# A change to a kernel

A Trainium2 kernel in raw Bass. Each change is traced through the code before it is run; then its result is given, and at the end why.

## The inputs

From the reference program:

~~~python
D_MODEL = 1024
BATCH = 1
SEQ = 256
DEPTH = 2
D_FF = 2816
FFN_RES_SCALE = 0.5
RMS_EPS = 1e-6
PLE_DIM = 256
QBLK = 128
A_HEADS = 8
A_KV_HEADS = 2
A_GROUP = A_HEADS // A_KV_HEADS
A_HEAD_DIM = 64
WINDOW = 128
B_HEADS = 8
B_Q_LORA = 256
B_KV_LORA = 128
B_NOPE_DIM = 64
B_ROPE_DIM = 32
B_V_DIM = 64
ROPE_THETA = 10000.0
C_HEADS = 16
C_HEAD_DIM = 64
FORGET_BIAS_CENTER = 3.0
N_EVEN = (DEPTH + 1) // 2
N_ODD = DEPTH // 2
EVEN_IN_SPLITS = (A_HEADS * A_HEAD_DIM, A_KV_HEADS * A_HEAD_DIM, A_KV_HEADS * A_HEAD_DIM, B_Q_LORA, B_KV_LORA, B_ROPE_DIM)
EVEN_IN_DIM = A_HEADS * A_HEAD_DIM + 2 * A_KV_HEADS * A_HEAD_DIM + B_Q_LORA + B_KV_LORA + B_ROPE_DIM
EVEN_MIX_DIM = A_HEADS * A_HEAD_DIM + B_HEADS * B_V_DIM
ODD_MIX_DIM = C_HEADS * C_HEAD_DIM
ODD_IN_DIM = 3 * ODD_MIX_DIM + C_HEADS
DEPTH_2 = 1
N_MEM = 256
EPS = 1e-6
NEG = -1e30
MOBA_HEADS = 8
MOBA_HD = 64
MOBA_WIDTH = MOBA_HEADS * MOBA_HD
MOBA_BLOCK = 256
MOBA_TOPK = 3
Q_CHUNK = 128
GMLP_GROUPS = 8
def setup_inputs(seed=0):
    out = dict(first_inputs(seed))
    for name, value in second_inputs(seed + 1).items():
        if name != "x":
            out[name + "_2"] = value
    return out
def setup_inputs(seed=0):
    import zlib
    import numpy as np
    out = dict(_drawn_inputs(seed))
    spreads = {}
    factors = {'ple_norm': 2.811,
     'ev_sinks': 3.7,
     'ev_cq_norm': 4.412,
     'ev_ckv_norm': 3.123,
     'norm_mix_g_2': 4.866,
     'gmlp_norm_g_2': 8.0,
     'norm_xa_g_2': 8.0,
     'norm_mem_g_2': 8.0,
     'norm_ffn_g_2': 30.88,
     'final_g_2': 31.968}
    for name, (base, spread) in spreads.items():
        noise = np.random.default_rng([zlib.crc32(name.encode()), seed]).standard_normal(out[name].shape)
        drawn = base * np.exp(spread * noise) if base else spread * noise
        out[name] = __import__('jax').numpy.asarray(drawn.astype(out[name].dtype))
    for name, factor in factors.items():
        out[name] = (out[name] * factor).astype(out[name].dtype)
    return out
~~~

## The kernel

This version passes the check below. Parts that the changes do not touch are left out, as marked.

~~~python
from contextlib import ExitStack
import concourse.bass as bass
from concourse import mybir
import numpy as np
F32 = mybir.dt.float32
F32R = mybir.dt.float32r
U32 = mybir.dt.uint32
BF16 = mybir.dt.bfloat16
ACT = mybir.ActivationFunctionType
ALU = mybir.AluOpType
AX = mybir.AxisListType.X
P = 128
T, D = 256, 1024
NT, KC = T // P, D // P
BLK, UB = 512, 4
# ... lines 16 to 23 left out
HEADS_M, DM = 8, 64
G_GRP, G_W = 8, 512
HEADS_X, DX = 4, 128
HEADS_P, NKEYS, TOPK = 8, 128, 16
# ... lines 28 to 31 left out
EC = 4
RING = 3
# ... lines 34 to 87 left out
class Signal:
    def __init__(self, sem):
        self.sem, self.count, self.value, self.counted = sem, 0, {}, False
    def mark(self, *name):
        self.count += 1
        self.value[name] = self.count
        return self.sem, 1
    def also(self, *name):
        self.value[name] = self.count
# ... lines 97 to 105 left out
def build(nc, a, stop=None):
    with ExitStack() as ctx:
        def sb(name, cols, dt=F32):
            return ctx.enter_context(nc.sbuf_tensor(name, [P] + list(cols), dt))
        def sem(name):
            return ctx.enter_context(nc.semaphore(name))
        pe_done, act_done = Signal(sem("pe_done")), Signal(sem("act_done"))
        dve_done, pool_done = Signal(sem("dve_done")), Signal(sem("pool_done"))
        unit_loaded = [sem(f"unit_loaded{i}") for i in range(RING)]
        consts_loaded, more_consts_loaded, gains_loaded = sem("consts_loaded"), sem("more_consts_loaded"), sem("gains_loaded")
        x_loaded, x_begun = [sem(f"x_loaded{i}") for i in range(2)], sem("x_begun")
        chunk_loaded = [[sem(f"chunk_loaded{u}_{b}") for b in range(UB - 1)] + [unit_loaded[u]] for u in range(2)]
# ... lines 118 to 128 left out
        a_hi, a_lo = sb("a_hi", [EC, T], F32R), sb("a_lo", [EC, T], F32R)
# ... lines 130 to 138 left out
        bank = [ctx.enter_context(nc.psum_tensor(f"bank{b}", [P, BLK], F32)) for b in range(8)]
# ... lines 140 to 183 left out
        def load_unit(sp, u):
            if u - RING in plain:
                sp.wait_ge(*pe_done["used", u - RING])
            elif u >= RING:
                sp.wait_ge(*dve_done["w_lo", u - RING])
            size = P * UB * BLK
            sp.dma_start(raw[:, u % RING, :, :].rearrange("p b n -> p (b n)"),
                         a["w"][stored[u] * size:(stored[u] + 1) * size].rearrange("(p n) -> p n", p=P)).then_inc(unit_loaded[u % RING], 16)
        def split_hi(act, u):
            if u < N_UNITS and u not in plain:
                act.wait_ge(unit_loaded[u % RING], 16 * (u // RING + 1))
                if u >= RING:
                    act.wait_ge(*pe_done["used", u - RING])
                act.activation(w_hi[:, u % RING, :, :], raw[:, u % RING, :, :], ACT.Copy).then_inc(*act_done.mark("w_hi", u))
# ... lines 198 to 202 left out
        def load_by_chunks(sp, u, meanwhile=None):
            size = P * UB * BLK
            unit = a["w"][stored[u] * size:(stored[u] + 1) * size].rearrange("(p b n) -> p b n", p=P, b=UB)
            for b in range(UB):
                sp.dma_start(raw[:, u, b, :], unit[:, b, :]).then_inc(chunk_loaded[u][b], 16)
# ... lines 208 to 220 left out
        def take(pe, u):
            pe.wait_ge(*act_done["w_hi", u])
            pe.wait_ge(*dve_done["w_lo", u])
            return u % RING
        def product(pe, out, s, b, width, hi, lo, start, stop):
            pe.matmul(out, hi, w_hi[:, s, b, 0:width], start=start, stop=False)
            pe.matmul(out, hi, w_lo[:, s, b, 0:width], start=False, stop=False)
            return pe.matmul(out, lo, w_hi[:, s, b, 0:width], start=False, stop=stop)
# ... lines 229 to 241 left out
        def scalar_lift(act, key, k0, chunks, b, gain_of, hi):
            act.wait_ge(*pe_done["lift", key, k0])
            for k in range(k0, min(k0 + 2, chunks)):
                act.activation(hi[:, k, :], bank[b][:, (k - k0) * T:(k - k0 + 1) * T], ACT.Copy,
                               scale=gain_of(k) if gain_of else 1.0).then_inc(*act_done.mark("lift_hi", key, k))
# ... lines 247 to 271 left out
        def scalar_first(act):
            for k in range(UB):
                act.wait_ge(*pe_done["lift", "ffa0", k])
                act.activation(x_hi[:, k, :], first_lift(k), ACT.Copy,
                               scale=gain("ffa0", k)).then_inc(*act_done.mark("lift_hi", "ffa0", k))
# ... lines 277 to 300 left out
        def wait_first(pe, k):
# ... lines 302 to 304 left out
            pe.wait_ge(*act_done["w_hi", k // UB, k % UB])
            pe.wait_ge(*dve_done["w_lo", k // UB, k % UB])
# ... lines 307 to 339 left out
        def a_at(first=0):
            return (lambda k: a_hi[:, first + k, :]), (lambda k: a_lo[:, first + k, :])
# ... lines 342 to 344 left out
        def tensor_plain_unit(pe, u, operand, ks, pair, width, base, name):
            pe.wait_ge(unit_loaded[u % RING], 16 * (u // RING + 1))
            for t in range(NT):
# ... lines 348 to 350 left out
                last.then_inc(*pe_done.mark("block", *name, t))
            pe_done.also("used", u)
        def tensor_unit(pe, u, operand, chunks, ks, pair, width, base=0, ready=None, between=None, name=None):
            hi, lo = operand
            s = u % RING
            for t in range(NT):
                if t == 1 and between:
                    between()
                for k in ks:
                    if ready and t == 0:
                        ready(k)
                    last = product(pe, bank[pair[t]][:, 0:width], s, base + k - ks[0], width, hi(k)[:, t * P:(t + 1) * P],
                                   lo(k)[:, t * P:(t + 1) * P], k == 0, k == chunks - 1)
                last.then_inc(*pe_done.mark("unit", u, t))
                if name:
                    pe_done.also("block", *name, t)
            pe_done.also("used", u)
# ... lines 368 to 380 left out
        def tensor_begin(pe, u, att, i):
# ... lines 382 to 384 left out
            pe.wait_ge(*dve_done["o_lo", att, i])
            last = product(pe, bank[6 + t][:, :], u % RING, k, BLK, a_hi[:, k, t * P:(t + 1) * P], a_lo[:, k, t * P:(t + 1) * P],
                           k == 0, False)
            if k == UB - 1:
                last.then_inc(*pe_done.mark("unit", u, t))
# ... lines 390 to 397 left out
        def vector_to_h(dve, stage, n, begun=False):
            pair = ((6, 7) if begun else (4, 5), (0, 1))[n]
            for t in range(NT):
                dve.wait_ge(*pe_done["block", stage, n, t])
# ... lines 402 to 408 left out
        def tensor_up(pe, key, c, u, between=None, ready=None, meanwhile=None, free=None):
            for i in range(2):
                s = u + i if u + i < 2 else take(pe, u + i)
                for t in range(NT):
# ... lines 413 to 422 left out
                    last.then_inc(*pe_done.mark("unit", u + i, t))
# ... lines 424 to 436 left out
        def take_down(pe, key, c):
            take(pe, ffn_down(key, c))
            pe.wait_ge(*act_done["a_hi", key, c])
            pe.wait_ge(*dve_done["a_lo", key, c])
# ... lines 441 to 449 left out
        def tensor_ffn(pe, n, prev, hand):
# ... lines 451 to 453 left out
            for c in range(1, NFC):
                def free(t, c=c):
# ... lines 456 to 472 left out
        def scalar_ffn(act, n, prev, hand):
            def silu(c):
                for t in range(NT):
                    act.wait_ge(*pe_done["up", n, c, t])
                    act.activation(gated[:, 2 * (c % 2) + t, :], bank[gu(c)[t]][:, 0:FC], ACT.Silu,
                                   scale=rstd(t)).then_inc(*act_done.mark("silu", n, c, t))
            def hi(c):
                b = c % 2
                act.wait_ge(*pe_done["back", n, c])
                act.activation(a_hi[:, 2 * b:2 * b + 2, :].rearrange("p f t -> p (f t)"), bank[TR[b]][:, :],
                               ACT.Copy).then_inc(*act_done.mark("a_hi", n, c))
# ... lines 484 to 501 left out
        def vector_ffn(dve, n, prev, hand):
# ... lines 503 to 510 left out
            def lo(c):
                b = c % 2
                dve.wait_ge(*act_done["a_hi", n, c])
                to = a_lo[:, 2 * b:2 * b + 2, :].rearrange("p f t -> p (f t)")
                dve.tensor_tensor(to, bank[TR[b]][:, :], f32(a_hi[:, 2 * b:2 * b + 2, :].rearrange("p f t -> p (f t)")),
                                  ALU.subtract).then_inc(*dve_done.mark("a_lo", n, c))
# ... lines 517 to 562 left out
        def scalar_ple_start(act, l, prev):
            act.wait_ge(p_loaded, 16 * (l + 1))
            act.wait_ge(*pe_done["used", ffn_down(f"ffb{l}", NFC - 2)])
            act.activation(a_hi[:, 2:4, :], ple_in, ACT.Copy).then_inc(*act_done.mark("ple_a_hi", l))
            scalar_normed(act, f"ple{l}", 0, f"ple{l}", prev, PLE_BANKS)
        def scalar_ple(act, l, prev, hand):
            key, g0, p0 = f"ple{l}", first[f"ple_gate{l}"], first[f"ple_proj{l}"]
            def gate(n):
                for t in range(NT):
                    act.wait_ge(*pe_done["block", key, n, t])
                    act.activation(ple_gate[:, t, n * BLK:(n + 1) * BLK], bank[GATE_BANKS[n][t]][:, :], ACT.Sigmoid,
                                   scale=rstd(t)).then_inc(*act_done.mark("ple_gate", l, n, t))
# ... lines 575 to 588 left out
        def vector_ple(dve, l, hand):
            key, g0, p0 = f"ple{l}", first[f"ple_gate{l}"], first[f"ple_proj{l}"]
            def adds(n):
                for t in range(NT):
                    cols = slice(n * BLK, (n + 1) * BLK)
                    dve.wait_ge(*act_done["ple_gate", l, n, t])
                    dve.wait_ge(*pe_done["block", key, "proj", n, t])
# ... lines 596 to 610 left out
        def pool_ple(pool, l):
            pool.wait_ge(*dve_done["o_lo", ("B", "C1")[l], 7])
            pool.dma_start(ple_in, a[f"p{l}"]).then_inc(p_loaded, 16)
            pool_root(pool, f"ple{l}", 0)
        def tensor_turn(pe, key, src, rows, i, m, b, free=()):
            for signal, name in free:
                pe.wait_ge(*signal[name])
            for j in range(i, i + m):
                for t in range(NT):
                    at = (j - i) * T + t * P
                    last = transpose_to(pe, bank[b][0:rows, at:at + P], src(t, j))
            last.then_inc(*pe_done.mark("turn", key, i))
        def turned_out(e, by, key, i, places, b, scale):
            e.wait_ge(*pe_done["turn", key, i])
            for r0, r1, c0, c1, place in places:
                if by == 0:
                    last = e.activation(place, bank[b][r0:r1, c0:c1], ACT.Copy, scale=scale)
                else:
                    last = e.tensor_scalar(place, bank[b][r0:r1, c0:c1], scale, None, ALU.mult)
            last.then_inc(*(act_done, dve_done)[by].mark("turned", key, i))
# ... lines 631 to 638 left out
        def scale_out(e, t, psum, place, col=0):
# ... lines 640 to 649 left out
        class Attention:
# ... lines 651 to 661 left out
            def soft(self, s):
                nk = len(self.keys(self.steps[s][0])) * P
                src = self.sc[:, s % 2, 0:2 * nk] if self.bias else bank[s % 2][:, 0:2 * nk]
# ... lines 665 to 672 left out
            def tensor_step(self, pe, s):
                key = self.key
                if self.at(s):
                    n, h0 = self.steps[s]
                    nk, k0, b = len(self.keys(n)) * P, self.keys(n)[0] * P, s % 2
                    if s >= 2:
                        pe.wait_ge(*(dve_done["biased", key, s - 2] if self.bias else act_done["exp", key, s - 2]))
                    elif self.prev:
                        pe.wait_ge(*act_done["exp", self.prev, 6 + s])
                    for j in range(2):
                        last = pe.matmul(bank[b][:, j * nk:(j + 1) * nk], self.q(h0 + j, n), self.k(h0 + j)[:, k0:k0 + nk],
                                         start=True, stop=True)
                    last.then_inc(*pe_done.mark("scores", key, s))
                if self.at(s - 2):
                    r, m, b = s - 2, 2 * len(self.keys(self.steps[s - 2][0])), 2 + s % 2
                    if r >= 2:
                        pe.wait_ge(*act_done["weights", key, r - 2])
                    elif self.prev:
                        pe.wait_ge(*act_done["weights", self.prev, 6 + r])
                    pe.wait_ge(*dve_done["scaled", key, r])
                    for j in range(m):
                        last = transpose_to(pe, bank[b][:, j * P:(j + 1) * P], self.ex_at(r)[:, j * P:(j + 1) * P])
                    last.then_inc(*pe_done.mark("weights", key, r))
                if self.at(s - 3):
                    r = s - 3
                    rn, rh = self.steps[r]
                    tiles, b = self.keys(rn), 4 + r % 2
                    if r >= 2:
                        pe.wait_ge(*dve_done["o_lo", key, r - 2])
                    elif self.prev:
                        pe.wait_ge(*dve_done["o_lo", self.prev, 6 + r])
                    pe.wait_ge(*act_done["weights", key, r])
                    for j in range(2):
                        for i, tile in enumerate(tiles):
                            last = pe.matmul(
                                bank[b][:, (j if self.wide else 0) * P:(j + 1 if self.wide else 1) * P], self.v(rh + j, tile),
                                ext[:, r % 2, (j * len(tiles) + i) * P:(j * len(tiles) + i + 1) * P],
                                start=i == 0 and (self.wide or j == 0), stop=i == len(tiles) - 1 and (self.wide or j == 1))
                    last.then_inc(*pe_done.mark("values", key, r))
# ... lines 712 to 733 left out
            def vector_step(self, dve, s):
                key, sink = self.key, self.sink
                if self.at(s):
# ... lines 737 to 739 left out
                    if self.diagonal:
                        block = self.soft(s)[:, :, nk - P:nk]
# ... lines 742 to 777 left out
                if self.at(s - 4):
# ... lines 779 to 781 left out
                    last.then_inc(*dve_done.mark("o_lo", key, s - 4))
# ... lines 783 to 822 left out
        def tensor_even(pe, prev, hand):
# ... lines 824 to 854 left out
            pe.wait_ge(*act_done["turned", "qa", 0])
            pe.wait_ge(*dve_done["turned", "qa", 2])
            for s in range(N_CHAIN):
# ... lines 858 to 860 left out
                if 8 <= s < 12:
                    pe.wait_ge(*(act_done, dve_done)[s % 2]["turned", "kb", 2 * (s - 8)])
                att_b.tensor_step(pe, s - 8)
                att_a.tensor_step(pe, s)
                if s < 8:
                    src, name, i, b, _, _ = turn_latent(s)
                    signal = (act_done, dve_done)[s % 2]
                    if s == 0:
                        free = [(dve_done, ("rotated", "q")), (act_done, ("kv", 0))]
                    elif s == 1:
                        free = [(dve_done, ("kv", 0))]
                    else:
                        free = [(signal, ("turned", turn_latent(s - 2)[1], turn_latent(s - 2)[2]))]
                    if s == 4:
                        free += [(dve_done, ("k_rope",))]
                    tensor_turn(pe, name, src, WB, i, 2, b, free)
                if BEGIN <= s < BEGIN + 8:
                    if s == BEGIN:
                        pe.wait_ge(*act_done["turned", "kb", 4])
                        pe.wait_ge(*dve_done["turned", "kb", 6])
                    tensor_begin(pe, o0, "A", s - BEGIN)
            def ready(k):
                pe.wait_ge(*dve_done["o_lo", "B", k])
            pe.wait_ge(*dve_done["o_lo", "B", 7])
            tensor_to_h(pe, "mix0", o0, mixed_at(), KC, ready, hand, begun=True)
        def out_pin(e, n, t):
# ... lines 887 to 889 left out
            e.wait_ge(*pe_done["block", "ev", n, t])
# ... lines 891 to 896 left out
        def out_q(e, t, n):
            e.wait_ge(*pe_done["block", "q", n, t])
            scale_out(e, t, bank[((6, 7), (4, 5))[n][t]][:, 0:384], flat_qb[:, t, n * 384:(n + 1) * 384],
                      8).then_inc(*(act_done, dve_done)[t].mark("q", n))
        def out_kv(e, t, n):
            e.wait_ge(*pe_done["block", "kv", n, t])
# ... lines 903 to 909 left out
        def scalar_even(act, prev, hand):
# ... lines 911 to 928 left out
            turned_out(act, 0, "ka", 0, whole(kt_a, 0, 1), 2, 1.0)
# ... lines 930 to 933 left out
            turned_out(act, 0, "qa", 0, turn_qa(0), 0, DA ** -0.5)
# ... lines 935 to 937 left out
            for s in range(N_CHAIN):
                att_a.scalar_step(act, s)
                att_b.scalar_step(act, s - 8)
                if s < 8 and s % 2 == 0:
                    _, name, i, b, scale, dst = turn_latent(s)
                    turned_out(act, 0, name, i, whole(dst, i, 2, WB), b, scale)
# ... lines 944 to 946 left out
        def vector_even(dve, hand):
# ... lines 948 to 973 left out
            turned_out(dve, 1, "qa", 2, turn_qa(2), 3, DA ** -0.5)
# ... lines 975 to 984 left out
            for s in range(N_CHAIN):
                att_b.vector_step(dve, s - 8)
                att_a.vector_step(dve, s)
                if s < 8 and s % 2:
                    _, name, i, b, scale, dst = turn_latent(s)
                    turned_out(dve, 1, name, i, whole(dst, i, 2, WB), b, scale)
# ... lines 991 to 1000 left out
        WC, SC = DC + 2, DC ** -0.5
# ... lines 1002 to 1009 left out
        def attend_c(half):
            h0 = 8 * half
            return Attention(f"C{half}", 8, up_to, lambda hd, n: qt_c[0:WC, h0 + hd, n * P:(n + 1) * P],
                             lambda hd: kt_c[0:WC, h0 + hd, :], lambda hd, t: values_c[:, t, h0 + hd, :],
                             (a_at(), x_at(4))[half], None, ex_c, prev="C0" if half else None,
                             diagonal=True, base=8 * half)
        att_c = [attend_c(0), attend_c(1)]
        def turn_c(half, j):
            i = 2 * (j % 4)
            src, name, scale, dst = ((q_in, f"qc{half}", SC, qt_c), (k_in, f"kc{half}", 1.0, kt_c))[j // 4]
            return (lambda t, x: src[:, t, 8 * half + x, :]), name, i, j % 4, scale, dst[:, 8 * half:8 * half + 8, :]
        def tensor_turn_c(pe):
# ... lines 1022 to 1024 left out
            for j in range(8):
                src, name, i, b, _, _ = turn_c(0, j)
                free = [((act_done, dve_done)[j % 2], ("turned", turn_c(0, j - 4)[1], i))] if j >= 4 else ()
                tensor_turn(pe, name, src, WC, i, 2, b, free)
        MIX1_BANKS = (0, 2, 1, 3)
        def tensor_odd(pe, prev, hand):
            o0 = first["od_in"]
            def unit(i):
                n, k0 = i // 2, 4 * (i % 2)
                take(pe, o0 + i)
                if n >= 2 and not k0:
                    pe.wait_ge(*act_done["c", (0, 1, 3, 4)[n - 2]])
                    pe.wait_ge(*dve_done["c", (0, 1, 3, 4)[n - 2]])
                tensor_unit(pe, o0 + i, x_at(), KC, range(k0, k0 + 4), PAIRS_C[n], BLK,
                            ready=(lambda k: wait_lift(pe, "mix1", k)) if n == 0 else None,
                            between=(lambda: tensor_normed(pe, "mix1", prev, 1, MIX1_BANKS)) if i == 0 else None,
                            name=("c", n) if k0 else None)
            unit(0)
            unit(1)
# ... lines 1044 to 1050 left out
            unit(2)
# ... lines 1052 to 1055 left out
            unit(3)
# ... lines 1057 to 1062 left out
            unit(4)
            unit(5)
            tensor_turn_c(pe)
            for signal, name in ((act_done, ("turned", "kc0", 4)), (dve_done, ("turned", "kc0", 6)), (act_done, ("c", 2)), (dve_done, ("c", 2))):
                pe.wait_ge(*signal[name])
            for s in range(N_CHAIN):
                if 8 <= s < 12:
                    pe.wait_ge(*act_done["turned", "qc1", 2 * (s - 8)])
                    pe.wait_ge(*dve_done["turned", "kc1", 2 * (s - 8)])
                att_c[1].tensor_step(pe, s - 8)
                att_c[0].tensor_step(pe, s)
                if s < 6:
                    unit(6 + s)
                if 6 <= s < 10:
# ... lines 1077 to 1079 left out
                    for j in (s - 6, s - 2):
                        src, name, i, _, _, _ = turn_c(1, j)
                        free = [((act_done, dve_done)[j // 4], ("turned", name, i - 2))] if s > 6 else ()
                        tensor_turn(pe, name, src, WC, i, 2, 6 + j // 4, free)
                if BEGIN + 1 <= s < BEGIN + 9:
                    if s == BEGIN + 1:
                        pe.wait_ge(*act_done["turned", "qc1", 6])
                        pe.wait_ge(*dve_done["turned", "kc1", 6])
                    tensor_begin(pe, first["od_out"], "C0", s - BEGIN - 1)
            def ready(k):
                pe.wait_ge(*dve_done["o_lo", "C1", k])
            pe.wait_ge(*dve_done["o_lo", "C1", 7])
            tensor_to_h(pe, "mix1", first["od_out"], mixed_at(), KC, ready, hand, begun=True)
        def out_c(e, t, n):
            e.wait_ge(*pe_done["block", "c", n, t])
# ... lines 1095 to 1101 left out
        def scalar_odd(act, prev, hand):
# ... lines 1103 to 1120 left out
            for j in range(0, 8, 2):
                _, name, i, b, scale, dst = turn_c(0, j)
                turned_out(act, 0, name, i, whole(dst, i, 2, WC), b, scale)
            for s in range(N_CHAIN):
# ... lines 1125 to 1130 left out
                if 6 <= s < 10:
                    _, name, i, _, scale, dst = turn_c(1, s - 6)
                    turned_out(act, 0, name, i, whole(dst, i, 2, WC), 6, scale)
            scalar_to_h(act, first["od_out"], KC, hand)
        def vector_odd(dve, hand):
# ... lines 1136 to 1169 left out
            for j in range(1, 8, 2):
                _, name, i, b, scale, dst = turn_c(0, j)
                turned_out(dve, 1, name, i, whole(dst, i, 2, WC), b, scale)
            for s in range(N_CHAIN):
# ... lines 1174 to 1179 left out
                if 6 <= s < 10:
                    _, name, i, _, scale, dst = turn_c(1, s - 2)
                    turned_out(dve, 1, name, i, whole(dst, i, 2, WC), 7, scale)
            vector_project_to_h(dve, "mix1", first["od_out"], KC, hand, begun=True)
        def vector_project_to_h(dve, stage, u0, chunks, hand, begun=False):
            per = chunks // UB
# ... lines 1186 to 1193 left out
        def pool_odd(pool):
            pool.wait_ge(*dve_done["o_lo", "B", 7])
# ... lines 1196 to 1208 left out
        att_m = Attention("M", HEADS_M, up_to, lambda hd, n: qt_m[:, hd, n * P:(n + 1) * P], lambda hd: kt_m[:, hd // 2, :],
                          lambda hd, t: values_m[:, t, hd, :], a_at(), None, ex_m, diagonal=True)
        PAIRS_M = ((4, 5), (6, 7), (4, 5), (6, 7), (6, 7), (6, 7), (6, 7), (6, 7), (6, 7))
        def turn_m(j):
            i = 2 * (j % 2)
            if j < 2:
                return (lambda t, x: flat_qk[:, t, x * P:(x + 1) * P]), "qm", i, DM ** -0.5, halves(
# ... lines 1216 to 1245 left out
        MB_BANKS = ((0, 1), (4, 5))
        def tensor_moba(pe, prev, hand):
            m0, mo, gm, kv, o2 = (first[n] for n in ("in2", "moba", "gmlp", "xkv", "out2"))
            def unit(i):
                n, k0 = i // 2, 4 * (i % 2)
                take(pe, m0 + i)
                if n >= 2 and not k0:
                    pe.wait_ge(*act_done["m", n - 2 if n < 4 else n - 1])
                    if n < 4:
                        pe.wait_ge(*dve_done["m", n - 2])
                tensor_unit(pe, m0 + i, x_at(), KC, range(k0, k0 + 4), PAIRS_M[n], BLK,
                            ready=(lambda k: wait_lift(pe, "mix2", k)) if n == 0 else None,
                            between=(lambda: tensor_moba_lift(pe, prev, 1)) if i == 0 else None, name=("m", n) if k0 else None)
            for i in range(8):
                unit(i)
# ... lines 1261 to 1279 stand in the diff
                for grp in range(G_GRP):
                    last = pe.matmul(bank[6 + t][:, grp * 64:(grp + 1) * 64], wm[:, grp, :],
                                     uv[:, t, 512 + grp * 64:512 + (grp + 1) * 64], start=True, stop=True)
                last.then_inc(*pe_done.mark("spatial", t))
            pe.wait_ge(mem_loaded, 16)
            for i in range(4):
# ... lines 1286 to 1289 left out
                for i in range(2):
                    pe.wait_ge(*dve_done["uz", 1])
                    tensor_lift(pe, "uz", uv_chunk, 2 * i, 4, (6, 7)[i])
            def memory_half(n, u, meanwhile=None):
                for i in range(2):
                    take(pe, u + i)
                    tensor_unit(pe, u + i, x_at(), KC, range(4 * i, 4 * i + 4), ((4, 5), (0, 1))[n], BLK,
# ... lines 1297 to 1309 stand in the diff
                            ready=(lambda k: wait_lift(pe, "uz", k)) if n == 0 else None, name=("mb", n))
            pe.wait_ge(*dve_done["weighed", "mb", 0])
            memory_half(1, kv + 2)
            def lift_gates(part):
                pe.wait_ge(*dve_done["weighed", "mb", part])
                for i in (0, 1):
                    tensor_lift(pe, "gates", gates_chunk, 4 * part + 2 * i, KC, (6, 7, 2, 3)[2 * part + i])
            lift_gates(0)
            for n in range(2):
                for i in range(2):
# ... lines 1320 to 1322 left out
                    take(pe, u)
                    if i == 0 and n == 0:
                        pe.wait_ge(*dve_done["weighed", "mb", 1])
# ... lines 1326 to 1332 left out
        def out_m(e, t, n):
            e.wait_ge(*pe_done["block", "m", n, t])
# ... lines 1335 to 1339 left out
            elif n < 5:
                last = e.activation(uv[:, t, (n - 3) * BLK:(n - 2) * BLK], psum, ACT.Gelu_apprx_tanh, scale=rstd(t))
            else:
                last = e.activation(gates[:, t, (n - 5) * BLK:(n - 4) * BLK], psum, ACT.Sigmoid, scale=rstd(t))
            return last
        def scalar_moba(act, prev, hand):
            m0, mo, gm, kv, o2 = (first[n] for n in ("in2", "moba", "gmlp", "xkv", "out2"))
# ... lines 1347 to 1360 left out
            act.wait_ge(*pool_done["cleared", "moba"])
            out_m(act, 0, 2).then_inc(*act_done.mark("m", 2))
            split_hi(act, m0 + 6 + LEAD)
            split_hi(act, m0 + 7 + LEAD)
            for t in range(NT):
                last = out_m(act, t, 3)
# ... lines 1367 to 1378 stand in the diff
            act.wait_ge(*act_done["m", 8])
            scalar_squares(act, "v", v_at, G_W, 24)
            split_hi(act, mo + LEAD)
            split_hi(act, mo + 1 + LEAD)
            for i in range(4):
                scalar_lift(act, "mem", 2 * i, KC, (6, 7, 2, 3)[i], lambda k: gain("mem", k), x_hi)
# ... lines 1385 to 1387 left out
            for i in range(2):
                scalar_lift(act, "uz", 2 * i, 4, (6, 7)[i], None, a_hi)
# ... lines 1390 to 1404 left out
        def out_mem(e, t, n):
            e.wait_ge(*pe_done["block", "mem", n, t])
            scale_out(e, t, bank[((4, 5), (0, 1))[n][t]][:, :], (kn, vn)[n][:, t, :],
                      32).then_inc(*(act_done, dve_done)[t].mark("kv_mem", n))
        def vector_moba(dve, hand):
            m0, mo, gm, kv, o2 = (first[n] for n in ("in2", "moba", "gmlp", "xkv", "out2"))
# ... lines 1411 to 1431 left out
            rotate(dve, "m", qk[:, :, :, 0:32], qk[:, :, :, 32:64], *trig("trig_m", DM // 2, 2 * HEADS_M),
                   shaped(arena[:, 13312:14336], NT, 16, 32), shaped(arena[:, 14336:15360], NT, 16, 32))
            split_lo(dve, m0 + 5 + LEAD)
            dve.wait_ge(*pool_done["cleared", "moba"])
            out_m(dve, 1, 2).then_inc(*dve_done.mark("m", 2))
            split_lo(dve, m0 + 6 + LEAD)
# ... lines 1438 to 1444 stand in the diff
                    split_lo(dve, m0 + 8 + s + LEAD)
            dve.wait_ge(gmlp_w_loaded, 16)
            dve.tensor_tensor(wm, wm, const("tri").unsqueeze(1).broadcast_to([P, G_GRP, P]),
                              ALU.mult).then_inc(*dve_done.mark("masked"))
            vector_mean(dve, "v", G_W, 24)
            dve.wait_ge(*pool_done["rstd", "v"])
            dve.wait_ge(gmlp_g_loaded, 16)
            for t in range(NT):
                dve.scalar_tensor_tensor(v_at(t), v_at(t), rstd(t, 24), g_row, ALU.mult,
                                         ALU.mult).then_inc(*dve_done.mark("v_normed", t))
            def weigh(key, first_col, n):
# ... lines 1456 to 1462 stand in the diff
                        dve.wait_ge(*dve_done["weighed", key, n])
                        dve.tensor_tensor(into, into, place, ALU.add).then_inc(*dve_done.mark("weighed", key, n))
            dve.wait_ge(*act_done["m", 8])
            for n in range(2):
                split_lo(dve, mo + n + LEAD)
                weigh("ma", 0, n)
# ... lines 1469 to 1480 left out
            for i in range(2):
                vector_lift(dve, "uz", 2 * i, 4, (6, 7)[i], None, a_hi, a_lo)
# ... lines 1483 to 1502 left out
        def pool_moba(pool):
            pool.wait_ge(*dve_done["o_lo", "C1", 7])
# ... lines 1505 to 1511 left out
            pool.wait_ge(*dve_done["o_lo", "M", 7])
# ... lines 1513 to 1516 left out
        att_x = Attention("X", HEADS_X, lambda n: [0, 1], lambda hd, n: qt_x[:, hd, n * P:(n + 1) * P], lambda hd: kt_x[:, hd, :],
                          lambda hd, t: vn[:, t, hd * DX:(hd + 1) * DX], a_at(), None, view(7168, 3, BLK), wide=True)
# ... lines 1519 to 1523 left out
        def tensor_cross(pe, prev, hand):
            q0 = first["xq"]
            def second_part():
                pe.wait_ge(*act_done["turned", "kx", 0])
                pe.wait_ge(*dve_done["turned", "kx", 2])
                tensor_normed(pe, "xa", prev, 1, XA_BANKS)
            for i in range(2):
                take(pe, q0 + i)
# ... lines 1532 to 1537 left out
            for signal, name in ((act_done, ("turned", "qx", 0)), (dve_done, ("turned", "qx", 2))):
                pe.wait_ge(*signal[name])
            for s in range(att_x.n_steps):
                att_x.tensor_step(pe, s)
            pe.wait_ge(*dve_done["o_lo", "X", 3])
            tensor_to_h(pe, "cross", first["xo"], a_at(), 4, None, hand)
        def scalar_cross_start(act, prev):
            scalar_normed(act, "xa", 0, "xa", prev, XA_BANKS)
            turned_out(act, 0, "kx", 0, whole(kt_x, 0, 2), 6, 1.0)
        def scalar_cross(act, prev, hand):
# ... lines 1548 to 1551 left out
            act.wait_ge(*pe_done["block", "xq", 0, 0])
            scale_out(act, 0, bank[4][:, :], qn_x[:, 0, :]).then_inc(*act_done.mark("xq"))
            turned_out(act, 0, "qx", 0, whole(qt_x, 0, 2), 0, DX ** -0.5)
            for s in range(att_x.n_steps):
                att_x.scalar_step(act, s)
            scalar_to_h(act, first["xo"], 4, hand)
        def vector_cross_start(dve):
            vector_normed(dve, "xa", 0, "xa", XA_BANKS)
            turned_out(dve, 1, "kx", 2, whole(kt_x, 2, 2), 7, 1.0)
        def vector_cross(dve, hand):
# ... lines 1562 to 1565 left out
            dve.wait_ge(*pe_done["block", "xq", 0, 1])
            scale_out(dve, 1, bank[5][:, :], qn_x[:, 1, :]).then_inc(*dve_done.mark("xq"))
            turned_out(dve, 1, "qx", 2, whole(qt_x, 2, 2), 1, DX ** -0.5)
            for s in range(att_x.n_steps):
# ... lines 1570 to 1581 left out
        place, value = view(15360, n_pairs, TOPK).bitcast(U32), view(15616, n_pairs, TOPK)
# ... lines 1583 to 1601 left out
        second_hi = (a_hi[:, :, :], x_hi[:, 0:EC, :], x_hi[:, EC:KC, :])
        second_lo = (a_lo[:, :, :], x_lo[:, 0:EC, :], x_lo[:, EC:KC, :])
# ... lines 1604 to 1613 left out
        def tensor_queries(pe, n):
            for step in range(2):
                if step == 0:
                    free = [(act_done, ("evacuated", n, 0)), (act_done, ("evacuated", n, 1))]
                    free += [(act_done, ("turned", ("peer", n - 1), 0))] if n else []
                else:
                    free = [(act_done, ("turned", ("peer", n - 1), 2))] if n else []
                tensor_turn(pe, ("peer", n), lambda t, i: qn[:, t, (PER * n + i) * P:(PER * n + i + 1) * P], P, 2 * step, 2,
                            step, free)
        def tensor_scores(pe, n):
            pe.wait_ge(*act_done["turned", ("peer", n), 2])
# ... lines 1625 to 1632 left out
        def scalar_queries(act, n):
            for i in (0, 2):
                turned_out(act, 0, ("peer", n), i, whole(qt[:, PER * n:PER * n + PER, :], i, 2), i // 2, 1.0)
# ... lines 1636 to 1641 left out
        def vector_eight(dve, key, lists, second):
# ... lines 1643 to 1645 left out
            for src, best, _ in lists:
                dve.max(best[:, cols], src).then_inc(*dve_done.mark("max", key, second))
            dve.wait_ge(*dve_done["max", key, second])
            for src, best, at in lists:
                dve.max_index(at[:, cols], best[:, cols], src).then_inc(*dve_done.mark("found", key, second))
            if not second:
                dve.wait_ge(*dve_done["found", key, second])
                for src, best, _ in lists:
                    dve.match_replace(src, best[:, cols], src, NEG * 1e3).then_inc(*dve_done.mark("replaced", key))
# ... lines 1655 to 1660 left out
        def vector_pairs(dve, n, second):
# ... lines 1662 to 1671 left out
            vector_eight(dve, ("pairs", n), [(cand[:, i, :], value[:, l, :], place[:, l, :])
# ... lines 1673 to 1678 left out
        def vector_ranks(dve):
# ... lines 1680 to 1683 left out
            dve.tensor_scalar(u32["a1"], place, 4, None, ALU.logical_shift_right).then_inc(*dve_done.mark("u", "a1"))
            dve.tensor_scalar(u32["a2"], place, 2, None, ALU.logical_shift_right).then_inc(*dve_done.mark("u", "a2"))
            dve.tensor_scalar(u32["b1"], place, 3, None, ALU.bitwise_and).then_inc(*dve_done.mark("u", "b1"))
            dve.tensor_scalar(u32["b2"], place, 12, None, ALU.bitwise_and).then_inc(*dve_done.mark("u", "b2"))
            dve.tensor_copy(buf["lt"], place).then_inc(*dve_done.mark("f", "lt"))
# ... lines 1689 to 1716 left out
        def vector_gather(dve, side, to):
# ... lines 1718 to 1724 left out
            dve_done.also("routed", to)
# ... lines 1726 to 1785 left out
        def load_table(sp, piece):
# ... lines 1787 to 1789 left out
            else:
                sp.wait_ge(*dve_done["weighed", (piece - N_TABLES + 1) * (PIECE // EC) - 1, 1])
# ... lines 1792 to 1797 left out
        def evacuate(act, n):
            for t in range(NT):
                act.wait_ge(*pe_done["block", "wide", n, t])
                psum = bank[PAIRS_P[n % 2][t]][:, :]
                if n < N_BLK:
                    act.activation(qn[:, t, n * BLK:(n + 1) * BLK], psum, ACT.Copy,
                                   scale=rstd(t)).then_inc(*act_done.mark("evacuated", n, t))
                else:
# ... lines 1806 to 1808 left out
                    act.activation(stages[c % N_STAGES][:, t, :], psum, ACT.Gelu_apprx_tanh,
                                   scale=rstd(t)).then_inc(*act_done.mark("evacuated", n, t))
# ... lines 1811 to 1820 left out
        def tensor_chunk_back(pe, c):
# ... lines 1822 to 1824 left out
            elif c > 2:
                pe.wait_ge(*dve_done["weighed", c - 2, 1])
# ... lines 1827 to 1832 left out
        def vector_weigh(dve, c):
# ... lines 1834 to 1838 left out
            for b in range(2):
                dve.wait_ge(*pe_done["back", "peer", c, b])
                dve.tensor_tensor(gated[:, 2 * b:2 * b + 2, :],
                                  bank[back_banks(c)[b]][:, :].rearrange("p (f t) -> p f t", f=2),
                                  tables[:, piece % N_TABLES, :, j + 2 * b:j + 2 * b + 2].rearrange("p t j -> p j t"),
                                  ALU.mult).then_inc(*dve_done.mark("weighed", c, b))
        def scalar_second(act, c):
            for b in range(2):
                act.wait_ge(*dve_done["weighed", c, b])
                act.activation(second_hi[c % 3][:, 2 * b:2 * b + 2, :], gated[:, 2 * b:2 * b + 2, :],
                               ACT.Copy).then_inc(*act_done.mark("second_hi_part", c, b))
            act_done.also("second_hi", c)
# ... lines 1851 to 1856 left out
        def tensor_last(pe):
            c, u = N_CHUNKS - 1, q0 + down_slot(N_CHUNKS - 1)
            take(pe, u)
            pe.wait_ge(*act_done["second_hi", c])
            pe.wait_ge(*dve_done["second_lo", c])
            take(pe, u + 1)
            for t in range(NT):
                for half in range(2):
                    for f in range(EC):
                        last = product(pe, bank[2 * t + half][:, :], (u + f // 2) % RING, 2 * (f % 2) + half, BLK,
# ... lines 1867 to 1869 left out
        def tensor_second(pe, c, i):
# ... lines 1871 to 1875 left out
            if c == 0 and i == 0:
                pe.wait_ge(*dve_done["weighed", 0, 1])
# ... lines 1878 to 1973 left out
        def pool_peer(pool):
            pool.wait_ge(*dve_done["o_lo", "X", 3])
# ... lines 1976 to 1995 left out
        def scalar_out(act):
# ... lines 1997 to 2006 left out
            act.activation(h[:, 1, out_cols(0)], last_gained, ACT.Copy,
                           scale=small[:, 33:34]).then_inc(*act_done.mark("out", 1, 0))
# ... lines 2009 to 2131 left out
        block = ctx.enter_context(nc.Block())
# ... lines 2133 to 2208 left out
~~~

## The check

Each version is built for the chip and then run in the instruction-level simulator with its race detector on. The run must end, and the outputs must be finite and agree with the reference within bounds. A version can fail by a data race, a semaphore race, a deadlock, NaN or inf, wrong values, a read of memory that it has not written, or a refusal by the build. The simulator fills memory that was never written with NaN and refuses most reads of bytes that still belong to an earlier tile.

## Change 1, to the kernel above

~~~diff
--- before.py
+++ after.py
@@ -1261,19 +1261,30 @@
             pe.wait_ge(*dve_done["rotated", "m"])
             for j in range(4):
                 src, name, i, _, _ = turn_m(j)
-                free = [((act_done, dve_done)[j % 2], ("turned", "qm", i))] if j >= 2 else ()
-                tensor_turn(pe, name, src, P, i, 2, j % 2, free)
+                tensor_turn(pe, name, src, P, i, 2, j)
+            unit(8)
             for signal, name in ((act_done, ("turned", "km", 0)), (dve_done, ("turned", "km", 2)), (act_done, ("m", 2)), (dve_done, ("m", 2))):
                 pe.wait_ge(*signal[name])
-            for s in range(att_m.n_steps):
+            for s in range(att_m.n_steps - 2):
                 att_m.tensor_step(pe, s)
-                if s < 10:
-                    unit(8 + s)
-            for n in range(2):
-                take(pe, mo + n)
-                if n == 0:
-                    pe.wait_ge(*dve_done["o_lo", "M", 7])
-                tensor_unit(pe, mo + n, a_at(), 4, range(4), ((4, 5), (0, 1))[n], BLK, name=("ma", n))
+                if s < 9:
+                    unit(9 + s)
+            def out_part(n, t):
+                for c in range(UB):
+                    pe.wait_ge(*dve_done["o_lo", "M", UB * t + c])
+                    last = product(pe, bank[MB_BANKS[n][t]][:, :], (mo + n) % RING, c, BLK, a_hi[:, c, t * P:(t + 1) * P],
+                                   a_lo[:, c, t * P:(t + 1) * P], c == 0, c == UB - 1)
+                last.then_inc(*pe_done.mark("block", "ma", n, t))
+            take(pe, mo)
+            take(pe, mo + 1)
+            out_part(0, 0)
+            att_m.tensor_step(pe, att_m.n_steps - 2)
+            pe.wait_ge(*dve_done["o_lo", "M", 6])
+            out_part(1, 0)
+            out_part(0, 1)
+            pe_done.also("used", mo)
+            out_part(1, 1)
+            pe_done.also("used", mo + 1)
             pe.wait_ge(*act_done["m", 8])
             for t in range(NT):
                 pe.wait_ge(*dve_done["v_normed", t])
@@ -1297,13 +1308,11 @@
                                 ready=(lambda k: wait_lift(pe, "mem", k)) if n == 0 else None, name=("mem", n) if i else None)
                     if i == 0 and meanwhile:
                         meanwhile()
-            pe.wait_ge(*dve_done["weighed", "ma", 0])
+            pe.wait_ge(*dve_done["weighed", "ma", 1])
             memory_half(0, gm, lift_uz)
             for n in range(2):
                 take(pe, kv + n)
-                if n == 0:
-                    pe.wait_ge(*dve_done["weighed", "ma", 1])
-                else:
+                if n == 1:
                     pe.wait_ge(*act_done["kv_mem", 0])
                     pe.wait_ge(*dve_done["kv_mem", 0])
                 tensor_unit(pe, kv + n, a_at(), 4, range(4), MB_BANKS[n], BLK,
@@ -1367,12 +1376,12 @@
             last.then_inc(*act_done.mark("m", 3))
             for j in (0, 2):
                 _, name, i, scale, places = turn_m(j)
-                turned_out(act, 0, name, i, places, j % 2, scale)
+                turned_out(act, 0, name, i, places, j, scale)
             for s in range(att_m.n_steps):
                 att_m.scalar_step(act, s)
                 if s < 10:
                     split_hi(act, m0 + 8 + s + LEAD)
-                    if s % 2:
+                    if s % 2 == 0:
                         for t in range(NT):
                             last = out_m(act, t, 4 + s // 2)
                         last.then_inc(*act_done.mark("m", 4 + s // 2))
@@ -1438,7 +1447,7 @@
             split_lo(dve, m0 + 7 + LEAD)
             for j in (1, 3):
                 _, name, i, scale, places = turn_m(j)
-                turned_out(dve, 1, name, i, places, j % 2, scale)
+                turned_out(dve, 1, name, i, places, j, scale)
             for s in range(att_m.n_steps):
                 att_m.vector_step(dve, s)
                 if s < 10:
@@ -1456,7 +1465,7 @@
                 for t in range(NT):
                     place = gates[:, t, first_col + n * BLK:first_col + (n + 1) * BLK]
                     dve.wait_ge(*pe_done["block", key, n, t])
-                    dve.tensor_tensor(place, bank[(MB_BANKS if first_col else ((4, 5), (0, 1)))[n][t]][:, :], place,
+                    dve.tensor_tensor(place, bank[MB_BANKS[n][t]][:, :], place,
                                       ALU.mult).then_inc(*dve_done.mark("weighed", key, n))
                     if first_col:
                         into = gates[:, t, n * BLK:(n + 1) * BLK]
~~~

### Trace

1. Hunks in order.
   - PE, turns: the four turns move from banks 0,1,0,1 with `free` waits to banks 0,1,2,3 without. `unit(8)` comes before the `turned` waits. The loop runs `att_m.n_steps - 2` trips with `unit(9 + s)` for s<9. The `ma` product becomes four `out_part` calls around one `tensor_step`.
   - PE, memory: `memory_half(0)` waits `weighed ma 1` instead of `ma 0`, and the later `ma 1` wait goes.
   - ACT: `turned_out` uses bank j, and `out_m` moves from odd s to even s.
   - DVE: `turned_out` uses bank j, and `weigh("ma")` reads `MB_BANKS` = ((0,1),(4,5)), not ((4,5),(0,1)).

2. Turn banks. PE writes bank j with `tensor_turn(pe, name, src, P, i, 2, j)`. ACT reads banks 0 and 2 (j=0,2), and DVE reads banks 1 and 3 (j=1,3). Each bank gets 2·256 = 512 fp32, one full bank. No bank is written twice, so the `free` waits protected nothing that remains. Could banks 2 and 3 still have an older reader? Units 0 to 7 use 4..7 through `PAIRS_M`. The mix2 lift is read before units 0 and 1 finish, since `ready` calls `wait_lift(pe, "mix2", k)` for k=0..7. The body of `tensor_moba_lift` is left out, but any lift bank is behind that wait. PE also waits `dve_done["rotated", "m"]`.

3. Reuse after the turns. Scores step 0 writes bank 0 after `turned km 0` on ACT and `turned km 2` on DVE. ACT marks km 0 after qm 0, and DVE marks km 2 after qm 2. The counts therefore cover all four bank reads, including banks 2 and 3, which the weights transposes use from s=2.

4. `unit(8)`. n=4 and k0=0, so it waits `act_done["m", 3]`, which ACT marks before its `turned_out` calls. Banks 6,7 held block 3, which ACT alone reads. `take` needs w_hi and w_lo of m0+8. LEAD is in lines left out. Only units 0 and 1 have `chunk_loaded` and a special path, which fits LEAD=2. With 2, `split_lo(m0+6+LEAD)` gives m0+8 before the turns, and `m0+7+LEAD` gives m0+9. No wait on `turned` stands in the way.

5. Loop and parity.
   - s=0: PE does scores 0 and unit 9, which closes block m 4. ACT does step 0, splits m0+8+LEAD, then `out_m` n=4, waiting `block m 4`.
   - s=1: unit 10 (n=5) waits `m 4`, already issued by ACT at s=0.
   - s=4: unit 13 closes block 6, and ACT evacuates n=6. Unit 14 at s=5 waits m 6.
   - s=8: unit 17 closes block 8, and ACT marks m 8. At s=9 no unit is left.
   
   ACT at s waits on PE at s, as `tensor_step(s)` needs only earlier ACT steps. Unit 9+s needs the split made at s+1-LEAD, which for LEAD=2 is trip s-1 on ACT and DVE. `split_hi(m0+8+s+LEAD)` with LEAD=2 waits `used m0+7+s`, already past. With LEAD=3 it waits `used m0+8+s`, which is also issued by PE trip s-1 or earlier. No cycle.

6. Are any attention steps lost? `steps` has 8 entries (8 heads by twos, two query tiles). Vector work reaches `at(s - 4)`, so the last o_lo is s=11 and n_steps would be 12; the definition itself is left out. The PE loop covers 0..9, then `tensor_step(10)` gives values r=7. Step 11 on PE would test at(11), at(9), at(8), all beyond 7. Nothing is lost.

7. Does o_lo index 4t+c mean tile t, chunk c? The even loop waits `turned kb 2*(s-8)` at s=8..11 for steps 0..3 of att_b. Steps 0..3 therefore walk head pairs and steps 4..7 the second tile. Step 4t+c writes chunk c of tile t, so `a_hi[:, c, t*P:...]` is written before its read, and o_lo subtracts the hi part, so hi is complete too.

8. Bank of each `out_part`.
   - (0,0), bank 0: last scores step 6. `tensor_step(9)` has waited `scaled 7`, which comes after the exponentials of step 7 and hence of step 6. Free.
   - (1,0), bank 4: last values r=6, read by ACT and DVE. `pe.wait_ge(*dve_done["o_lo", "M", 6])` closes it.
   - (0,1), bank 1: scores step 7, behind `scaled 7`.
   - (1,1), bank 5: values r=7. Its own first wait is only o_lo 4, yet it starts by writing bank 5. Is o_lo 7 seen first? `out_part(0,1)` waited o_lo 7 at c=3 earlier in the same PE queue. Closed.
   
   Each group owns a whole bank, and values r=7 run in bank 5 after group (0,0) is complete. By the Trainium skill's account of first_mm, clearing bits reaches only the bank written, so no partial sum is spoiled.

9. Deadlock around `take(pe, mo + 1)`. This take precedes `tensor_step(10)`, while DVE reaches o_lo 7 only after values 7. Where is w_lo of mo+1 made? Trip s=9 splits m0+17+LEAD, and the following code splits mo+LEAD, so mo = m0+18. With LEAD=2 trip 9 makes mo+1. It needs `used m0+16` and ACT/DVE step 9, which depend on PE steps up to 9. Only LEAD=1 would close a cycle (mo+1 split after the loop). Step 4 favours 2, and 3 is also safe.

10. `used` values. `used mo` is set after (0,1), the last read of slot mo%3, and `used mo+1` after (1,1). mo+2 goes to the third slot, behind `used mo-1`. After the loop DVE splits mo+LEAD and mo+1+LEAD, needing at most `used mo+1`, and PE reaches that without any `weighed`. The old `("unit", mo, t)` marks vanish; no printed line waits on them.

11. Readers of ma. DVE waits `block ma n t`, then reads `MB_BANKS[n][t]`, the same bank PE wrote. PE marks in order (0,0),(1,0),(0,1),(1,1), and each name has its own count, so the DVE order n then t is served. `memory_half(0)` overwrites 4,5, now ma n=1, and waits `weighed ma 1`, whose final mark is t=1. mb n=0 in 0,1 is behind the same wait, since ma 0 is weighed earlier. mb n=1 in 4,5 keeps `kv_mem 0`, and `memory_half(1)` keeps `weighed mb 0`.

12. Earlier writes to uv and gates by ACT come one trip sooner, but after unit 9, hence after `rotated` and all `turned` waits. Sources used before the attention are finished by then. Layout lines are left out.

13. Weighing: the riskiest new access is `out_part(1,1)` writing bank 5, closed by the o_lo 7 wait in `out_part(0,1)`. The remaining doubt is LEAD and hidden waits on dropped marks. The forecast is a pass.

Verdict before the run: it passes the check (chance of passing: 88 in 100).

### Result

The version passed the check. It also gave the right result on a Trainium2 chip.

## Why change 1 passed

A near version failed with a data race:

~~~text
PsumBankConflict: PSUM bank conflict (core 0): Activation READ(bank5) and the earlier PE WRITE(bank5) both use PSUM bank 5, partitions 0-31, and nothing orders them: the earlier instruction is PE instruction #5324 and engine Activation is only synchronized with PE instructions through #5305.
Prior Instruction I-6423 :  PE Matmult wait:S[dve_done]>=741 out=[dt.float32@bank5_set:[[512, 128], [1, 512]]] in=[dt.float32r@w_hi_set+5120:[[6144, 128], [1, 512]], dt.float32r@a_hi_set+640:[[1024, 128], [1, 128]]] start_tensor_calc=False stop_tensor_calc=False tile_size=(128, 128) tile_position=(0, 0) 
[cut]
~~~

From that version to this one:

~~~diff
--- before.py
+++ after.py
@@ -1273,13 +1273,13 @@
                 for c in range(UB):
                     pe.wait_ge(*dve_done["o_lo", "M", UB * t + c])
-                    last = product(pe, bank[((4, 5), (0, 1))[n][t]][:, :], (mo + n) % RING, c, BLK, a_hi[:, c, t * P:(t + 1) * P],
+                    last = product(pe, bank[MB_BANKS[n][t]][:, :], (mo + n) % RING, c, BLK, a_hi[:, c, t * P:(t + 1) * P],
                                    a_lo[:, c, t * P:(t + 1) * P], c == 0, c == UB - 1)
                 last.then_inc(*pe_done.mark("block", "ma", n, t))
             take(pe, mo)
             take(pe, mo + 1)
-            out_part(1, 0)
+            out_part(0, 0)
             att_m.tensor_step(pe, att_m.n_steps - 2)
             pe.wait_ge(*dve_done["o_lo", "M", 6])
-            out_part(0, 0)
+            out_part(1, 0)
             out_part(0, 1)
             pe_done.also("used", mo)
@@ -1309,11 +1309,9 @@
                     if i == 0 and meanwhile:
                         meanwhile()
-            pe.wait_ge(*dve_done["weighed", "ma", 0])
+            pe.wait_ge(*dve_done["weighed", "ma", 1])
             memory_half(0, gm, lift_uz)
             for n in range(2):
                 take(pe, kv + n)
-                if n == 0:
-                    pe.wait_ge(*dve_done["weighed", "ma", 1])
-                else:
+                if n == 1:
                     pe.wait_ge(*act_done["kv_mem", 0])
                     pe.wait_ge(*dve_done["kv_mem", 0])
@@ -1468,5 +1466,5 @@
                     place = gates[:, t, first_col + n * BLK:first_col + (n + 1) * BLK]
                     dve.wait_ge(*pe_done["block", key, n, t])
-                    dve.tensor_tensor(place, bank[(MB_BANKS if first_col else ((4, 5), (0, 1)))[n][t]][:, :], place,
+                    dve.tensor_tensor(place, bank[MB_BANKS[n][t]][:, :], place,
                                       ALU.mult).then_inc(*dve_done.mark("weighed", key, n))
                     if first_col:
~~~

The tightest place is PSUM bank 5. The last attention step, r=7, puts its values there (`b = 4 + r % 2`), and ACT reads the bank before `o_lo` 7 exists.

The near version used `((4, 5), (0, 1))[n][t]`, so `out_part(0, 1)` wrote bank 5. Its loop waits chunk by chunk: c=0, 1 and 2 wait only for `o_lo` 4, 5 and 6. The message's offsets match c=2, t=1: `a_hi` 2·256+128 = 640, and `w_hi` 2·2048+2·512 = 5120. If ids count matmuls, values r=7 end at #5305, `out_part(0, 0)` takes 12, chunks 0 and 1 take 6, and chunk 2 begins at #5324. ACT was synchronized only through #5305, so its read and that write are unordered.

Now `MB_BANKS` puts `out_part(0, 1)` in bank 1, behind `scaled` 7, and `out_part(1, 1)` in bank 5. On PE's queue `out_part(0, 1)` waits for `o_lo` 7 at c=3 first. `out_part(1, 0)` writes bank 4 after `pe.wait_ge(*dve_done["o_lo", "M", 6])`.

The deciding rule is the message's and the Trainium skill's (PSUM page): two engines may not touch one bank and quadrant unordered.

The trace in hindsight. The forecast was right. Step 8 decided it: it asked whether `o_lo` 7 is seen before `out_part(1,1)` writes bank 5, and closed it with the c=3 wait of `out_part(0,1)`, the very order the near version lacked.

Step 9 is false at "Only LEAD=1 would close a cycle": with LEAD=0, trip 9 splits only m0+17, so `take(pe, mo)` before step 10 would close one too.

Steps 4, 5, 9 and 10 rest on the left-out value of `LEAD`, steps 2 and 12 on left-out bodies and layout, and steps 6 and 7 on the left-out step list. The pass settles the deadlock doubt and, in the simulator, the bank doubts; the chip run gave the right result.

To carry over. When a product's output banks are remapped onto banks that a preceding pipeline still drains, check that the wait seen before the first write to each bank covers that bank's last reader, since per-chunk waits inside the product may come after its first write.
